# Two-layer trunk of pooling, convolution, gated linear attention and feed-forward

A Trainium2 kernel in Tile, and a series of changes to it. Each change is traced through the code, then its result is given.

The kernel keeps the activations `x` as eight feature tiles of 128 partitions by 512 tokens and runs a pooling and convolution mixer, a gated linear attention mixer and two feed-forward blocks over them. The float32 operands of the projections are split into a high and a low `F32R` part, and `accumulate` forms three passes of matmuls in one PSUM bank; parts of the products use a seven-product block scheme built by `seven_weights`. Weights stream by DMA into the tags "raw" and "sum", are split on ScalarE and VectorE, and are consumed by TensorE, for the most part in the order of timed events given to `at`. Tile makes every semaphore and hands out slots per tag, while the `after` and `tick` counters place small pieces of work between matmuls. At the end `last` sums squares per tile, applies the `fin` gains, forms the reciprocal root per token and stores the result in two token halves.

## The inputs

The reference program's inputs, by name, type and shape:

~~~text
x: float32 [1, 512, 1024]
mix_norm: float32 [2, 1024]
ffn_norm: float32 [2, 1024]
ab_w_in: float32 [1, 1024, 2048]
pool_w: float32 [1, 4, 128, 128]
pool_b: float32 [1, 512]
pool_scale: float32 [1, 512]
sc_conv_w: float32 [1, 3, 512]
sc_conv_b: float32 [1, 512]
ab_w_out: float32 [1, 1024, 1024]
gla_w_in: float32 [1, 1024, 3088]
gla_w_g2: float32 [1, 16, 512]
gla_b_g: float32 [1, 512]
gla_norm: float32 [1, 256]
gla_w_out: float32 [1, 1024, 1024]
ffn_w_up: float32 [2, 1024, 5632]
ffn_conv_w: float32 [2, 3, 2816]
ffn_conv_b: float32 [2, 2816]
ffn_w_down: float32 [2, 2816, 1024]
final_norm: float32 [1024]
~~~

## The kernel

This version passes the check below. Parts that the changes do not touch are left out, as marked.

~~~python
from contextlib import ExitStack
import concourse.bass as bass
import concourse.tile as tile
from concourse import mybir
from concourse._compat import with_exitstack
F32 = mybir.dt.float32
F32R = mybir.dt.float32r
I32 = mybir.dt.int32
RSQRT_BITS = float(0x5F3759DF)
AF = mybir.ActivationFunctionType
ALU = mybir.AluOpType
P = 128
T = 512
D = 1024
KD = D // P
DFF = 2816
NF = DFF // P
WINDOWS = (2, 4, 8, 16)
CHUNK = 64
NCH = T // CHUNK
NTT = T // P
HEADS = 4
EPS = 1e-6
VG = 1040
RANK = 16
STACK = 96
VG_COLS = (272, 256, 256, 256)
VG_K = ((3, 3, 2), (4, 4), (4, 4), (4, 4))
WBLK = 1024
WPITCH = WBLK + 64
SKEW = 19
VG_SKEW = 48
NBIG = 41
NSIDE = 8
AHEAD = 1
H = T // 2
HK = KD // 2
QUARTER = HK * P
TILE_ORDER = (0, 4, 1, 5, 2, 6, 3, 7)
UNIT = 1.364
MM = 0.2272
PAIR = 7 * UNIT
PLAIN = 8 * UNIT
NORM = 0.46
PE_AT = {"p1": 0, "p2": 1, "p6": 3, "p5": 5, "p7": 6, "p4": 9, "p3": 11}
LEFT = {
# ... lines 47 to 49 left out
DOWN_SEVEN = ("p1", "p2", "p6", "p5", "p7", "p3", "p4")
PE_AT_FIRST = {"p1": 0, "p2": 1, "p3": 2, "p6": 3, "p5": 4, "p7": 7, "p4": 9}
PE_AT_LAST = {"p1": 0, "p2": 1, "p6": 3, "p5": 5, "p7": 6, "p3": 7, "p4": 8}
NPLAIN = NF - KD
DOWN_K = (7, 7)
DOWN_AT = (0, 7)
NDOWN = 6
COLS = {}
_n = 0
for _name, _w in (
    ("mix0", 8), ("mix1", 8), ("ffn0", 8), ("ffn1", 8), ("fin", 8),
    ("pool_b", 4), ("pool_scale", 4), ("sc_w", 12), ("sc_b", 4),
    ("b_g", 4), ("gnorm", 2),
    ("fw0", 66), ("fw1", 66), ("fb0", 22), ("fb1", 22),
):
    COLS[_name] = _n
    _n += _w
NCOLS = _n
@with_exitstack
def trunk_kernel(ctx, tc, xT, cols, gain0, w_lead, w_ab, w_pool, w_abo, w_vg, w_qk, w_r, w_g2, w_go, w_up, w_dn, w_ds, out):
    nc = tc.nc
    V, S, G, PE = nc.vector, nc.scalar, nc.gpsimd, nc.tensor
    cp = ctx.enter_context(tc.tile_pool(name="cp", bufs=1))
    big = ctx.enter_context(tc.tile_pool(name="big", bufs=NBIG))
    wp = ctx.enter_context(tc.tile_pool(name="wp", bufs=3))
    wsp = ctx.enter_context(tc.tile_pool(name="wsp", bufs=4))
    hp = ctx.enter_context(tc.tile_pool(name="hp", bufs=2))
    sp = ctx.enter_context(tc.tile_pool(name="sp", bufs=2))
    ps = ctx.enter_context(tc.tile_pool(name="ps", bufs=8, space=bass.MemoryType.PSUM))
    def slot(dt=F32, name="s"):
        return big.tile([P, T], dt, tag="s", name=name)
    stage = {}
    def open_stage(name, bufs=NSIDE):
        if "stack" in stage:
            stage["stack"].close()
        stage["stack"] = ctx.enter_context(ExitStack())
        stage[name] = stage["stack"].enter_context(tc.tile_pool(name=name, bufs=bufs))
    def side(dt=F32, name="s"):
        return stage["side"].tile([P, T], dt, tag="s", name=name)
    open_stage("side")
    def half(name):
        return hp.tile([P, H], F32, tag="h", name=name)
    def bank(name="ps"):
        return ps.tile([P, T], F32, tag="ps", name=name)
    xall = cp.tile([P, KD * T], F32, tag="x", name="xall")
    x3 = xall.rearrange("p (k t) -> p k t", k=KD)
    x = [xall[:, k * T : (k + 1) * T] for k in range(KD)]
    xh = [cp.tile([P, T], F32R, tag=f"xh{k}", name=f"xh{k}") for k in range(KD)]
    xl = [cp.tile([P, T], F32R, tag=f"xl{k}", name=f"xl{k}") for k in range(KD)]
    colt = cp.tile([P, NCOLS], F32, tag="cols", name="colt")
    def col(name, i=0):
        c = COLS[name] + i
        return colt[:, c : c + 1]
    gains = cp.tile([P, KD], F32, tag="gains", name="gains")
    lead = []
    def lead_load(k0, k1):
        raw = wp.tile([P, WBLK], F32, tag="raw", name="raw_lead")[:, : (k1 - k0) * T]
        for c in (slice(0, 2 * P), slice(2 * P, T)) if k0 == 0 else (slice(0, (k1 - k0) * T),):
            nc.sync.dma_start(raw[:, c], w_lead[:, k0 * T + c.start : k0 * T + c.stop])
        lead.append((raw, k0, k1))
    def x_load(k):
        nc.sync.dma_start(x[k], xT[k * P : (k + 1) * P, :])
    nc.scalar.dma_start(gains, gain0)
    x_load(0)
    lead_load(0, 1)
# ... lines 115 to 124 left out
    x_load(7)
    nc.sync.dma_start(colt, cols)
    cp.tile([P, 32], F32, tag="gap", name="gap")
    ones = cp.tile([P, P], F32, tag="ones", name="ones")
    V.memset(ones, 1.0)
    ones_r = cp.tile([P, P], F32R, tag="ones_r", name="ones_r")
    V.tensor_copy(ones_r, ones)
    warm_in = sp.tile([P, 1], F32, tag="warm", name="warm_in", bufs=1)
    S.activation(warm_in, ones[:, 0:1], AF.Abs_reciprocal_sqrt)
    warm = ps.tile([P, T], F32, tag="ps", name="warm")
    def warm_up(n):
        for i in range(n):
            PE.matmul(warm[:, :P], ones, ones, start=True, stop=True)
    warm_up(8)
    eps_t = cp.tile([P, 1], F32, tag="eps", name="eps_t")
    V.memset(eps_t, EPS)
    half3 = cp.tile([P, 1], F32, tag="half3", name="half3")
    V.memset(half3, 1.5)
    ident = cp.tile([P, P], F32, tag="ident", name="ident")
    G.memset(ident, 1.0)
    G.affine_select(ident, ident, [[-1, P]], ALU.is_equal, 0.0, base=0, channel_multiplier=1)
    inv = cp.tile([P, 16], F32, tag="inv", name="inv")
    for t in range(16):
        G.memset(inv[:, t : t + 1], 1.0 / (t + 1))
    def f32(ap):
        return ap.bitcast(F32)
    def split(hi, lo, src):
        S.activation(hi, src, AF.Copy)
        V.tensor_tensor(lo, src, f32(hi), ALU.subtract)
    def down_blocks():
        yield from ((j, k0, kt) for k0, kt in zip(DOWN_AT, DOWN_K) for j in range(4))
        yield from ((j, k0, kt) for j in range(4, KD) for k0, kt in zip(DOWN_AT, DOWN_K))
    def weight_order():
        for j in range(4):
            for b in (4 + j, 8 + j, j):
                yield w_ab[b], KD, P
        for j in TILE_ORDER:
            yield w_abo[j], KD, P
        for l in range(2):
            for j, k0, kt in down_blocks():
                yield w_dn[l, j, :, k0 * P : (k0 + kt) * P], kt, P, SKEW * (l == 1 and j == KD - 1)
            if l == 0:
                off = 0
                for n, ks in zip(VG_COLS, VG_K):
                    for kt in ks:
                        yield w_vg[:, off : off + kt * n], kt, n, VG_SKEW
                        off += kt * n
                for j in TILE_ORDER:
                    yield w_go[j], KD, P
    NBLOCKS = sum(1 for _ in weight_order())
    order = weight_order()
# ... lines 176 to 178 left out
    def fetch_steps():
        src, kt, n, *skew = next(order)
        fetched[0] += 1
        m = kt * n
        h0 = skew[0] if skew else 0
        raw = wp.tile([P, WBLK], F32, tag="raw", name="raw")[:, :m]
        loads.append(nc.sync.dma_start(raw, src).ins)
        parts = []
        def high():
            parts.append(wsp.tile([P, WPITCH], F32R, tag="hi", name="hi")[:, h0 : h0 + m])
            S.activation(parts[0], raw, AF.Copy)
        def low():
            parts.append(wsp.tile([P, WPITCH], F32R, tag="lo", name="lo")[:, h0 : h0 + m])
            V.tensor_tensor(parts[1], raw, f32(parts[0]), ALU.subtract)
            ready.append([t.rearrange("p (k n) -> p k n", k=kt) for t in parts])
        return high, low
    def fetch():
        high, low = fetch_steps()
        high()
        low()
    def ensure(n):
        while fetched[0] < n:
            fetch()
    def weights():
        while len(ready) <= AHEAD and fetched[0] < NBLOCKS:
            fetch()
        return ready.pop(0)
    pending = []
    done = [0]
    def after(n, fn):
        pending.append((done[0] + n, fn))
    def tick():
        done[0] += 1
        due = [p for p in pending if p[0] <= done[0]]
        for p in due:
            pending.remove(p)
        for p in due:
            p[1]()
    def accumulate(out, wh, wl, ah, al, first=True, last=True, step=None, cut=0, loose=False, each=None):
        n = len(ah)
        if cut:
            accumulate(out, wh, wl, ah[:cut], al[:cut], first, False)
            accumulate(out, wh[:, cut:, :], wl[:, cut:, :], ah[cut:], al[cut:], False, last)
            return
        for i, (w, a) in enumerate(((wh, ah), (wh, al), (wl, ah))):
            for k in range(n):
                PE.matmul(
                    out, w[:, k, :], a[k], start=first and i == 0 and k == 0, stop=last and i == 2 and k == n - 1,
                    skip_group_check=loose,
                )
                if each:
                    each()
            if step:
                step()
    def project(rhs_h, rhs_l, fl, advance=True, cut=0):
        h, l = weights()
        o = bank(fl)
        accumulate(o, h, l, rhs_h, rhs_l, cut=cut)
        if advance:
            tick()
        return o
    def pre_split(k, gname):
        done = S.activation(xh[k], x[k], AF.Copy, scale=col(gname, k))
        V.scalar_tensor_tensor(xl[k], x[k], col(gname, k), f32(xh[k]), ALU.mult, ALU.subtract)
        return done.ins
    def square_acc(k, acc, ts=slice(0, T)):
        if k == 0 and ts.start == 0:
            S.activation(acc[:, ts], x[0][:, ts], AF.Square)
            return
        sq = slot(name="sq")
        S.activation(sq[:, ts], x[k][:, ts], AF.Square)
        V.tensor_tensor(acc[:, ts], acc[:, ts], sq[:, ts], ALU.add)
    def rsqrt_small(dst, ssum, n, width, between=None):
        v = sp.tile([P, n], F32, tag=f"v{n}", name="v")
        V.tensor_scalar(v, ssum, 1.0 / width, EPS, ALU.mult, ALU.add)
        y = sp.tile([P, n], F32, tag=f"y{n}", name="y")
        S.activation(y, ssum, AF.Abs_reciprocal_sqrt, bias=eps_t, scale=1.0 / width)
        if between:
            between()
        t = sp.tile([P, n], F32, tag=f"t{n}", name="t")
        V.tensor_tensor(t, y, v, ALU.mult)
        V.scalar_tensor_tensor(t, t, -0.5, y, ALU.mult, ALU.mult)
        V.scalar_tensor_tensor(dst, t, 1.5, y, ALU.add, ALU.mult)
    def norm_wide(acc, width, name="rs"):
        ah, al = slot(F32R, "nh"), slot(F32R, "nl")
        y, t, rs = slot(name="ny"), slot(name="nt"), slot(name=name)
        b = []
        def totals():
            b.append(bank("ss"))
            PE.matmul(b[0], ones_r, ah, start=True, stop=False)
            PE.matmul(b[0], ones_r, al, start=False, stop=True)
        return rs, (
            lambda: S.activation(ah, acc, AF.Copy),
            lambda: V.tensor_tensor(al, acc, f32(ah), ALU.subtract),
            totals,
            lambda: S.activation(y, b[0], AF.Abs_reciprocal_sqrt, bias=eps_t, scale=1.0 / width),
            lambda: S.activation(t, y, AF.Square),
            lambda: V.scalar_tensor_tensor(t, b[0], width * EPS, t, ALU.add, ALU.mult),
            lambda: S.activation(t, t, AF.Identity, bias=half3, scale=-0.5 / width),
            lambda: V.tensor_tensor(rs, t, y, ALU.mult),
        )
    def spread_small(y, n):
        b = bank("bc")[:, : n * P]
        for c in range(n):
            PE.matmul(
                b[:, c * P : (c + 1) * P], y[:, c : c + 1].broadcast_to([P, P]), ident, start=True, stop=True
            )
        return b
    def sums(acc, c0=0, n=NTT):
        b = bank("ss")
        for c in range(n):
            PE.matmul(b[:, c : c + 1], acc[:, (c0 + c) * P : (c0 + c + 1) * P], ones[:, 0:1], start=True, stop=True)
        return b
    def norm_rows(acc, first, second):
        y4 = sp.tile([P, NTT], F32, tag="y4", name="y4")
        rs = slot(name="rs")
        after(first, lambda: rsqrt_small(y4, sums(acc)[:, :NTT], NTT, D))
        after(second, lambda: S.activation(rs, spread_small(y4, NTT), AF.Copy))
        return y4, rs
# ... lines 298 to 308 left out
    def conv3(u, wname, bname, j, nj):
        tap = conv_steps(u, wname, bname, j, nj)
        return [tap(i) for i in range(3)][0]
# ... lines 312 to 317 left out
    def mix_parts(i, gname, minus_gain):
        m = {}
        def scale():
            m["x"] = slot(name="xg")
            S.activation(m["x"], x[i], AF.Copy, scale=col(gname, i))
# ... lines 323 to 349 left out
    def operands(mixed):
        def of_x(ks, ts):
            return [xh[k][:, ts] for k in ks], [xl[k][:, ts] for k in ks]
        def of_mix(n, ts):
            return [mixed[i][n][0][:, ts] for i in k1], [mixed[i][n][1][:, ts] for i in k1]
# ... lines 355 to 360 left out
    def at(t, fn):
        events.append((t, len(events), fn))
# ... lines 363 to 382 left out
    def seven_weights(src, base, pool, sums, behind=False, lead=None, later=0.0, begin=(26.0, 20.0, 15.4, 9.7), early=0.0):
        w = {}
        def load_sum():
            s31 = w["s31"] = stage[pool].tile([P, WBLK], F32, tag="sum", name="s31", bufs=sums)
            part = src[:, None, D : D + QUARTER].broadcast_to([P, 2, QUARTER])
            nc.sync.dma_start(s31.rearrange("p (a n) -> p a n", a=2), part)
        def add_sum():
            part = src.rearrange("p (a n) -> p a n", a=4)[:, 0:4:3, :]
            G.dma_start(w["s31"].rearrange("p (a n) -> p a n", a=2), part, accum_op=ALU.add)
        def load_left():
            w["raw", 0] = wp.tile([P, WBLK], F32, tag="raw", name="raw")
            nc.sync.dma_start(w["raw", 0], src[:, :D])
        def load_right():
            w["raw", 1] = wp.tile([P, WBLK], F32, tag="raw", name="raw")
            nc.sync.dma_start(w["raw", 1][:, QUARTER:], src[:, D + QUARTER :])
        def tiles(kind, wide):
            if wide:
                return wsp.tile([P, WPITCH], F32R, tag=kind, name=kind)[:, SKEW : SKEW + WBLK]
            tag, bufs = "s" + kind[0], 2 if pool == "up" else 1
            return stage[pool].tile([P, T + 64], F32R, tag=tag, name=tag, bufs=bufs)[:, SKEW : SKEW + T]
        def high(name, src, wide=True):
            h = tiles("hi", wide)
            S.activation(h, src(), AF.Copy)
            w[name] = (h, src)
        def low(name, wide=True):
            h, src = w[name]
            lo = tiles("lo", wide)
            V.tensor_tensor(lo, src(), f32(h), ALU.subtract)
            w[name] = (h, lo)
        def s2_sum():
            s2 = w["raw", 1][:, :QUARTER]
            V.scalar_tensor_tensor(
                s2, w["s31"][:, QUARTER:], -1.0, w["raw", 0][:, :QUARTER], ALU.mult, ALU.subtract
            )
        def s4_sum():
            s2 = w["raw", 1][:, :QUARTER]
            V.tensor_tensor(s2, w["raw", 0][:, QUARTER:], s2, ALU.subtract)
        def queued_sum():
            with tc.issue_after(loads[-1]):
                load_sum()
        at(base - begin[0], queued_sum if behind else load_sum)
        at(base - begin[1], add_sum)
        steps = (
            (lambda: high("a1", lambda: w["raw", 0])), (lambda: low("a1")), (lambda: high("s31p", lambda: w["s31"])),
            s2_sum, (lambda: high("s2", lambda: w["raw", 1][:, :QUARTER], False)), (lambda: low("s2", False)),
            s4_sum, (lambda: high("a2", lambda: w["raw", 1])), (lambda: low("s31p")), (lambda: low("a2")),
        )
        when = (-6.75, -4.35, -2.7, -2.4, -1.65, -0.95, -0.3, 1.55, 1.5, 3.3)
        if pool == "up":
            when = (*when[:7], *((2.2, 1.5, 4.4) if lead is not None else (0.4, 1.5, 3.3)))
        if pool == "gla":
            when = (-6.75, -4.35, -2.1, -1.6, -0.9, -0.2, 0.5, 4.4, 1.5, 5.3)
        if lead is not None and lead < 2:
            when = ((-9.5, -7.6, 2.6, -8.3, -7.0, -6.0, -5.3, -4.5, 4.3, -2.6), (-3.9, -1.9, -1.2, -2.4, -1.65, -0.95, -0.3, 2.4, 1.5, 4.6))[lead]
        at(base - (18.0 if lead == 0 else begin[2]), load_left)
        at(base - (13.0 if lead == 0 else begin[3]), load_right)
        for n, (t, step) in enumerate(zip(when, steps)):
            at(base + t + ((0, 0, 1.2, 1.2, 0.6, 0.6)[lead or 0] if 3 <= n <= 6 else later if n == 0 else 0.0) - (early if n < 7 else 0.0), step)
        return w
    def seven_product(w, b, ops, name, out, first, ts, only=None, low_last=False):
        if out not in b:
            b[out] = bank("st" + out)
# ... lines 445 to 456 left out
    def negated(gname, t):
        minus = sp.tile([P, HK], F32, tag="mg", name="minus_gain", bufs=1)
        at(t, lambda: V.tensor_scalar(minus, colt[:, COLS[gname] + HK : COLS[gname] + KD], -1.0, None, ALU.mult))
        return minus
    def mix_out(name, gname, acc, lead, fetched):
        mixed = [None] * HK
        tile = 3 * KD * MM
        t = start = -KD * tile
        minus = negated(gname, start)
        o, ends = {}, {}
        def part(n, ks, first, last):
            if first:
                o[n] = (bank(name), *ready.pop(0))
            out, h, lo = o[n]
            accumulate(out, h[:, ks, :], lo[:, ks, :], y_h[ks], y_l[ks], first, last, loose=True)
        for ks, first in ((slice(0, 6), True), (slice(6, KD), False)):
            for n in range(lead):
                at(t, lambda n=n, ks=ks, first=first: part(n, ks, first, not first))
                t += 3 * (ks.stop - ks.start) * MM
                ends[n] = t
        for n in range(lead, KD):
            at(t, lambda n=n: part(n, slice(0, KD), True, True))
            t += tile
            ends[n] = t
        for n in range(fetched, KD):
            t = start + n * tile
            block(t - 13.0, t - 10.0, t - 8.5)
        parts = [mix_parts(i, gname, minus) for i in range(HK)]
        sq = {}
        def outputs(n, j, e):
            def low():
                V.scalar_tensor_tensor(xl[j], x[j], col(gname, j), f32(xh[j]), ALU.mult, ALU.subtract)
            def square():
                sq[n] = acc if n == 0 else slot(name="sq")
                S.activation(sq[n], x[j], AF.Square)
                if 0 < n < KD - 1 and n != 2:
                    G.dma_start(acc if n % 2 else sq[2], sq[n], accum_op=ALU.add)
            def add_square():
                V.tensor_tensor(acc, acc, sq[2], ALU.add)
                V.tensor_tensor(acc, acc, sq[n], ALU.add)
            at(e + 0.1, lambda: V.tensor_tensor(x[j], o[n][0], x[j], ALU.add))
            at(e + 0.9, lambda: S.activation(xh[j], x[j], AF.Copy, scale=col(gname, j)))
            if j < HK:
                at(e + 1.6, parts[j][0])
                at(e + 2.3, square)
                at(e + 1.8, low)
                at(e + 3.0, parts[j][1])
            else:
                _, _, sums, high, split_low = parts[j - HK]
                def done():
                    mixed[j - HK] = split_low()
                at(e + 1.0, sums)
                at(e + 1.9, low)
                at(e + 2.0, high)
                at(e + 3.2, done)
                at(e + 3.3, square)
                if n == KD - 1:
                    at(e + 5.6, add_square)
        for n, j in enumerate(TILE_ORDER):
            outputs(n, j, ends[n])
        return mixed
    def ffn(l, acc, mixed, finish, ahead, halves_last=False):
# ... lines 519 to 526 left out
            def gelu():
                S.activation(q["a"], q["a"], AF.Gelu)
                ms[j] = q["a"]
# ... lines 530 to 533 left out
        def seven(j, base):
# ... lines 535 to 540 left out
            def keep(dst):
                S.activation(dst, b["x"][:, :H], AF.Copy)
            def keep_p1():
                q["k"] = slot(name="kk")
                keep(q["k"][:, lo_t])
# ... lines 546 to 551 left out
            def u_scaled():
                V.tensor_tensor(q["u"], q["u"], rs, ALU.mult)
# ... lines 554 to 556 left out
            ):
# ... lines 558 to 562 left out
                for i in range(3) if j == 0 and name in ("p2", "p3") else (None,):
                    wait = 1.5 * UNIT if (name, i) == ("p2", 2) else (i or 0) * UNIT / 3
                    at(t + wait, lambda a=(name, out, first, ts, i, j == 0 and name in ("p2", "p3")): product(*a))
            late = UNIT + NORM if j == 0 else 0.0
            at(base + 1.45, keep_p1)
# ... lines 568 to 580 left out
        def split_m():
            j = len(mh)
            pool = stage["dn"] if j < NDOWN // 2 else big
            mh.append(pool.tile([P, T], F32R, tag="s", name="mh"))
            ml.append(pool.tile([P, T], F32R, tag="s", name="ml"))
            split(mh[j], ml[j], ms[j])
        mixed_m = {}
        def mix_m(i, t):
            def low_part():
# ... lines 590 to 592 left out
                mixed_m["p1", i] = h, lo
                split(h, lo, ms[NPLAIN + i][:, lo_t])
            def right_part():
                h, lo = slot(F32R, "bh"), slot(F32R, "bl")
                split(h, lo, ms[NPLAIN + HK + i])
                mixed_m["p2", i] = h[:, lo_t], lo[:, lo_t]
                mixed_m["p3", i] = h[:, hi_t], lo[:, hi_t]
            def sums():
                m1, m2 = ms[NPLAIN + i], ms[NPLAIN + HK + i]
                V.tensor_tensor(m1[:, lo_t], m1[:, lo_t], m1[:, hi_t], ALU.subtract)
                V.tensor_tensor(m1[:, hi_t], m2[:, hi_t], m1[:, hi_t], ALU.subtract)
                V.tensor_tensor(m2[:, hi_t], m1[:, lo_t], m2[:, hi_t], ALU.add)
                V.tensor_tensor(m2[:, lo_t], m2[:, hi_t], m2[:, lo_t], ALU.subtract)
            def ta_part():
                split(xh[i], xl[i], ms[NPLAIN + i])
                mixed_m["p5", i] = xh[i][:, lo_t], xl[i][:, lo_t]
                mixed_m["p7", i] = xh[i][:, hi_t], xl[i][:, hi_t]
            def tb_part():
                h, lo = xh[HK + i], xl[HK + i]
                split(h, lo, ms[NPLAIN + HK + i])
                mixed_m["p6", i] = h[:, hi_t], lo[:, hi_t]
                mixed_m["p4", i] = h[:, lo_t], lo[:, lo_t]
# ... lines 615 to 618 left out
            at(t + 4.0, tb_part)
        for t, part in zip((5.9, 6.3, 7.99 * UNIT, 11.5, 12.0, 12.7, 13.4, 14.1), norm):
            at(t, part)
        def gelu_table():
            ready_in = sp.tile([P, 1], F32, tag="warm", name="warm", bufs=1)
            S.activation(ready_in, f32(ones_r)[:, 0:1], AF.Gelu)
        at(16.9, gelu_table)
        seven(0, 0.0)
# ... lines 627 to 637 left out
        def down(j, k0, kt):
            h, lo = ready.pop(0)
            first = j not in o
            if j not in o:
                o[j] = bank("dn")
            accumulate(o[j], h, lo, mh[k0 : k0 + kt], ml[k0 : k0 + kt], first, k0 + kt == NPLAIN, loose=True)
        def down_half(half, k0, kt):
            if half == 0:
                late[k0] = ready.pop(0)
            h, lo = late[k0]
            ts = slice(half * H, half * H + H)
            if k0 == 0:
                o["half"] = bank("dn")
            accumulate(
                o["half"][:, :H], h, lo,
                [m[:, ts] for m in mh[k0 : k0 + kt]], [m[:, ts] for m in ml[k0 : k0 + kt]],
                k0 == 0, k0 + kt == NPLAIN, each=tick,
            )
        def down_seven(p, base):
            w = seven_weights(w_ds[l, p], base, "dn", 2)
            b, q = {}, {}
            def product(name):
                if not ops:
                    for n in LEFT:
                        ops[n] = lambda n=n: ([mixed_m[n, i][0] for i in k1], [mixed_m[n, i][1] for i in k1])
                b["yz"] = o.get(2 * p)
                out, first, ts = {
                    "p1": ("x", True, lo_t), "p2": ("yz", False, lo_t), "p6": ("x", False, lo_t),
                    "p5": ("z", True, lo_t), "p7": ("x", False, lo_t), "p3": ("yz", False, hi_t),
                    "p4": ("x", False, lo_t),
                }[name]
                seven_product(w, b, ops, name, out, first, ts)
            def keep(tile, ts):
                if tile not in q:
                    q[tile] = slot(name=tile)
                S.activation(q[tile][:, ts], b["x"][:, lo_t], AF.Copy)
            def add_p5(tile):
                V.tensor_tensor(q[tile][:, hi_t], b["z"][:, lo_t], q[tile][:, hi_t], ALU.add)
            for n, name in enumerate(DOWN_SEVEN):
                at(base + n * UNIT, lambda name=name: product(name))
            at(base + 1 * UNIT + 0.1, lambda: keep("kk", lo_t))
            at(base + 3 * UNIT + 0.1, lambda: keep("kk", hi_t))
            at(base + 4 * UNIT + 0.2, lambda: add_p5("kk"))
            at(base + 5 * UNIT + 0.1, lambda: keep("uu", hi_t))
            at(base + 5 * UNIT + 0.6, lambda: add_p5("uu"))
            at(base + 7 * UNIT + 0.1, lambda: keep("uu", lo_t))
            return q
        def add_x(j, out, ts=slice(0, T)):
            V.tensor_tensor(out, out, rs[:, ts], ALU.mult)
            V.tensor_tensor(x[j][:, ts], out, x[j][:, ts], ALU.add)
        def add_left(p):
            kk = parts[p]["kk"]
            V.tensor_tensor(kk, o[2 * p], kk, ALU.add)
            add_x(2 * p, kk)
        def add_right(p):
# ... lines 693 to 703 left out
        def plain_down(j):
            nonlocal t
            while blocks and (blocks[0][0] == j or (j == 0 and blocks[0][0] < 4)):
                jj, k0, kt = blocks.pop(0)
                first = t < base + 9.5 * UNIT
                block(t - 16.0, t - (9.3 if first else 6.0), t - (7.0 if first else 4.5))
                if halves_last and jj == KD - 1:
                    at(t, lambda a=(0, k0, kt): down_half(*a))
                    t += 1.5 * kt * MM
# ... lines 713 to 719 left out
        def done_left(p):
            at(t + 0.3, lambda: add_left(p))
            at(t + 2.3, lambda: finish(2 * p))
        def done_right(p, t):
            at(t, lambda: add_right(p))
            at(t + 2.4, lambda: finish(2 * p + 1))
# ... lines 726 to 753 left out
    def lead_split(n):
        raw, k0, k1 = lead[n]
        hi = wsp.tile([P, WPITCH], F32R, tag="hi", name="hi_lead")[:, : (k1 - k0) * T]
        lo = wsp.tile([P, WPITCH], F32R, tag="lo", name="lo_lead")[:, : (k1 - k0) * T]
# ... lines 758 to 766 left out
    def lead_x(k):
        S.activation(xh[k], x[k], AF.Copy, scale=gains[:, k : k + 1])
        V.scalar_tensor_tensor(xl[k], x[k], gains[:, k : k + 1], f32(xh[k]), ALU.mult, ALU.subtract)
# ... lines 770 to 800 left out
        def first_norm():
            for step in norm.pop() if norm else ():
                step()
# ... lines 804 to 833 left out
    pw_raw = wp.tile([P, WBLK], F32, tag="raw", name="raw_pw")[:, : 4 * P]
# ... lines 835 to 877 left out
    def v_tile(c):
        return slot(name="vt") if c == NTT - 1 else stage["gla"].tile([P, T], F32, tag="v", name="vt", bufs=NSIDE - 2)
    vtok = [[v_tile(c) for _ in range(2)] for c in range(NTT)]
    gl = [sp.tile([P, STACK], F32, tag="gl", name="gl", bufs=4) for _ in range(NTT)]
    for c in range(NTT):
        G.memset(gl[c], 0.0)
    def vcols(c, a, n):
        return vtok[c][a // T][:, a % T : a % T + n]
    y4 = sp.tile([P, NTT], F32, tag="y4", name="y4")
    y4n = sp.tile([P, NTT], F32, tag="y4", name="y4n")
# ... lines 888 to 895 left out
    def g2_split():
        S.activation(g2, g2_raw, AF.Copy)
        V.tensor_tensor(g2[64:STACK, :], g2_raw[64:STACK, :], f32(g2[64:STACK, :]), ALU.subtract)
# ... lines 899 to 909 left out
    def gate_sizes(h):
        e = heads[h]["e"] = slot(name="e")
        S.activation(e, heads[h]["z"], AF.Abs)
    def log_gate(h):
        e = heads[h]["e"]
        S.activation(e, e, AF.Exp, scale=-1.0)
    def log_gate2(h):
        e = heads[h]["e"]
        S.activation(e, e, AF.Ln, bias=1.0)
# ... lines 919 to 933 left out
    def decays2(h):
        enb = heads[h]["enb"] = slot(name="enb")
        S.activation(enb, heads[h]["bc"], AF.Exp, scale=-1.0 / 16.0)
# ... lines 937 to 963 left out
    def pairs(ap, odd):
        return ap.rearrange("p (a b c) -> p a b c", a=NTT, b=2)[:, :, odd, :]
    wide = [P, NTT, CHUNK]
    def last_decay(q, odd):
        return pairs(q["eb"], odd)[:, :, CHUNK - 1 : CHUNK]
# ... lines 969 to 978 left out
    def keys2(h):
# ... lines 980 to 984 left out
        dec = q["dec"] = sp.tile([P, NTT], F32, tag="dec", name="dec", bufs=4)
# ... lines 986 to 1033 left out
    def out_norm(h, t, root=2.2):
        q = heads[h]
        small = {}
        def squares():
            two = [slot(name="ot") for _ in range(2)]
            q["ot"] = [two[p // 2][:, p % 2 * 256 : p % 2 * 256 + 256] for p in range(NTT)]
            small["s"] = sp.tile([P, NTT], F32, tag="os", name="os")
# ... lines 1041 to 1044 left out
        def mean():
            small["v"] = sp.tile([P, NTT], F32, tag="v4", name="v")
            V.tensor_scalar(small["v"], small["s"], 1.0 / 256, EPS, ALU.mult, ALU.add)
        def factor():
            r = sp.tile([P, NTT], F32, tag="t4", name="t")
            y = sp.tile([P, NTT], F32, tag="oy", name="oy")
            f = q["f"] = sp.tile([P, NTT], F32, tag="of", name="of")
# ... lines 1052 to 1056 left out
            V.tensor_tensor(f, y, y4, ALU.mult)
        def scale():
            for p in range(NTT):
                S.activation(q["ot"][p], q["o"][p], AF.Copy, scale=q["f"][:, p : p + 1])
# ... lines 1061 to 1072 left out
        def gate():
            V.scalar_tensor_tensor(sil[i], heads[h]["yt"][e], col("gnorm", e), sil[i], ALU.mult, ALU.mult)
        def high():
            y_h[i] = slot(F32R, "yh")
            S.activation(y_h[i], sil[i], AF.Copy)
        def low():
            y_l[i] = slot(F32R, "yl")
            V.tensor_tensor(y_l[i], sil[i], f32(y_h[i]), ALU.subtract)
# ... lines 1081 to 1085 left out
        def done():
            mixed[i] = low()
# ... lines 1088 to 1096 left out
    def next_block(lead=13.0, high=8.0, low=6.6):
        block(t - lead, t - high, t - low)
# ... lines 1099 to 1130 left out
    def settle(b, out):
        b[out] = bank("st" + out)
        PE.matmul(b[out][:, : P // 2], ones, ones[:, : P // 2], start=True, stop=True, skip_group_check=True)
    def pair(src, kind, h, between=None, early=0.0, begin=(26.0, 20.0, 15.4, 9.7), calm=None):
        nonlocal t
        w = seven_weights(src[h], t, "gla", 2, begin=[b + (early if i > 1 else 0.0) for i, b in enumerate(begin)], early=early)
# ... lines 1137 to 1152 left out
        def add_p5(tile):
            V.tensor_tensor(q[tile][:, hi_t], b["z"][:, lo_t], q[tile][:, hi_t], ALU.add)
# ... lines 1155 to 1158 left out
        def right_done():
            heads[h]["k"] = q["k"]
        def left_scaled():
            V.tensor_tensor(q["r"], q["r"], rs, ALU.mult)
        def right_scaled():
            V.scalar_tensor_tensor(q["n"], q["n"], -1.0, rs, ALU.mult, ALU.mult)
        def silu(i, tile):
            sil[2 * h + i] = q[tile]
            S.activation(q[tile], q[tile], AF.Silu)
# ... lines 1168 to 1190 left out
    def head_keys(h, d=0.0):
        at(t + d, lambda: keys(h))
        at(t + d + 2.4, lambda: keys2(h))
# ... lines 1194 to 1197 left out
    def head_kv(h):
        then(1.3, lambda: kv(h))
        at(t + 0.1, lambda: states(h))
    def head_out(h, root=2.2):
        then(3.0, lambda: outputs(h))
        out_norm(h, t + 0.1, root)
    def head_rows(h):
        then(0.9, lambda: rows(h))
# ... lines 1206 to 1209 left out
    def head_gates(h, d, split):
        for e in range(2):
            out_gate(h, e, t + d + 0.75 * e, split)
    gates_of(0, t - 4.0)
    pair(w_qk, "qk", 0, calm=0)
    head_keys(0, 0.2)
    gates_of(1, t - 4.0)
    at(t + 4.0, lambda: log_gate3(3))
    pair(w_qk, "qk", 1)
    head_keys(1, 0.2)
    gates_of(2, t - 3.0)
    head_scores(0)
    pair(w_qk, "qk", 2, {3: (lambda: head_kv(0),)}, 1.6, (17.5, 12.5, 13.5, 9.0))
    head_keys(2, 0.2)
    gates_of(3, t - 5.0)
    head_out(0, 4.5)
    head_scores(1)
    pair(w_qk, "qk", 3, {3: (lambda: head_kv(1),)}, 4.6)
    head_keys(3, 0.2)
    head_out(1)
    head_scores(2)
    pair(w_r, "r", 0, {3: (lambda: head_kv(2),)}, 4.6)
    head_out(2)
    head_scores(3)
    pair(w_r, "r", 1, {3: (lambda: head_rows(0), lambda: head_kv(3))}, 4.6)
    head_gates(0, -1.0, 1.5)
    head_rows(1)
    head_out(3, 2.6)
    pair(w_r, "r", 2, early=3.4)
    head_gates(1, 4.5, 1.5)
    pair(w_r, "r", 3, {1: (lambda: head_rows(2),), 5: (lambda: head_rows(3),)}, 1.2, (20.0, 14.5, 13.0, 9.0), 1)
    head_gates(2, -5.0, 1.5)
    head_gates(3, 3.0, 1.5)
    for i in range(2):
        block(t - 9.5 + 2.5 * i, t - 6.0 + 3.5 * i, t - 4.8 + 4.0 * i)
    run_plan()
    acc = slot(name="acc")
    open_stage("up")
    ready_in = sp.tile([P, 1], F32, tag="warm", name="warm", bufs=1)
    tc.keep_in_program_order(S.activation(ready_in, ones[:, 0:1], AF.Abs_reciprocal_sqrt))
    mixed = mix_out("go", "ffn1", acc, 2, 2)
    squares = []
    first_out = out[0]
    second_out = out[1].rearrange("(t a) b -> t (a b)", a=KD // 2)
    tokens = []
    def last(j, half=None):
        if not squares:
            squares.append(slot(name="acc"))
        acc = squares[0]
        if half is None:
            square_acc(j, acc)
            S.activation(x[j], x[j], AF.Copy, scale=col("fin", j))
            if j == KD - 2:
                table = sp.tile([P, 1], F32, tag="warm", name="warm", bufs=1)
                S.activation(table, ones[:, 0:1], AF.Abs_reciprocal_sqrt)
            return
        ts = slice(half * 256, half * 256 + 256)
        sq = slot(name="sq")[:, :256]
        S.activation(sq, x[j][:, ts], AF.Square)
        y2 = sp.tile([P, 2], F32, tag="y2", name="y2")
        b = []
        def part(i, t):
            if not b:
                b.append(bank("ss"))
            for c in range(2):
                PE.matmul(
                    b[0][:, c : c + 1], t[:, c * P : (c + 1) * P], ones[:, 0:1],
                    start=i == 0 and c == 0, stop=i == 1, skip_group_check=True,
                )
        def root():
            y = sp.tile([P, 2], F32, tag="v2", name="y")
            t = sp.tile([P, 2], F32, tag="t2", name="t")
            S.activation(y, b[0][:, :2], AF.Abs_reciprocal_sqrt, bias=eps_t, scale=1.0 / D)
            V.scalar_tensor_tensor(t, b[0][:, :2], D * EPS, y, ALU.add, ALU.mult)
            V.scalar_tensor_tensor(t, t, -0.5 / D, y, ALU.mult, ALU.mult)
            V.scalar_tensor_tensor(y2, t, 1.5, y, ALU.add, ALU.mult)
        if half == 0:
            S.activation(x[j][:, ts], x[j][:, ts], AF.Copy, scale=col("fin", j))
            def both():
                part(0, acc[:, ts])
                part(1, sq)
                root()
            def spread():
                tokens.append(spread_small(y2, 2))
                scale_first((0, 2, 4))
            after(14, both)
            after(25, spread)
            return
        xf = slot(name="xf")[:, :256]
        V.tensor_scalar(xf, x[j][:, ts], col("fin", j), None, ALU.mult)
        scale_first((6,))
        to = [[bank("to") for e in range(2)] for c in range(2)]
        def turn(k):
            for c in range(2):
                at = ts.start + c * P
                src = xf[:, c * P : (c + 1) * P] if k == j else x[k][:, at : at + P]
                PE.transpose(to[c][k // 4][:, k % 4 * P : k % 4 * P + P], src, ident)
        for k in range(5):
            turn(k)
        part(0, acc[:, ts])
        part(1, sq)
        for k in range(5, KD):
            turn(k)
        root()
        for c in range(2):
            res = [slot(name="res") for e in range(2)]
            S.activation(res[0], to[c][0], AF.Copy, scale=y2[:, c : c + 1])
            V.tensor_scalar(res[1], to[c][1], y2[:, c : c + 1], None, ALU.mult)
            for e in range(2):
                queue = nc.scalar if c and e else nc.sync
                queue.dma_start(second_out[c * P : (c + 1) * P, e * T : (e + 1) * T], res[e])
    def scale_first(ks):
        ts, b = slice(0, 256), tokens[0]
        for k in ks:
            o3 = x3[:, k : k + 2, ts]
            V.tensor_tensor(o3, o3, b[:, None, :256].broadcast_to([P, 2, 256]), ALU.mult)
            nc.sync.dma_start(first_out[k * P : (k + 2) * P, :].rearrange("(a p) t -> p a t", p=P), o3)
    ffn(1, acc, mixed, last, 0, True)
_OUTS = [((2, D, T // 2), "float32")]
def _blocks(w, n):
    k = w.shape[0] // P
    b = w.shape[1] // n
    return w.reshape(k, P, b, n).transpose(2, 1, 0, 3).reshape(b, P, k * n)
def kernel(**inputs):
    import numpy as np
    import concourse.bacc as _bacc
    from concourse.bass_utils import run_bass_kernel_spmd as _run
    a = {k: np.asarray(v) for k, v in inputs.items()}
    def chunks(v):
        return v.reshape(-1, P).T
    cols = np.concatenate(
        [chunks(a["mix_norm"][0]), chunks(a["mix_norm"][1]), chunks(a["ffn_norm"][0]), chunks(a["ffn_norm"][1]),
         chunks(a["final_norm"]), chunks(a["pool_b"][0]), chunks(a["pool_scale"][0]),
         chunks(a["sc_conv_w"][0]), chunks(a["sc_conv_b"][0]), chunks(a["gla_b_g"][0]), chunks(a["gla_norm"][0]),
# ... lines 1344 to 1346 left out
    gw = a["gla_w_in"][0]
    vg = np.concatenate([gw[:, 1024:1280], gw[:, 3072:3088], gw[:, 1280:2048]], axis=1).reshape(KD, P, VG)
    parts, c0 = [], 0
    for n, ks in zip(VG_COLS, VG_K):
        k0 = 0
        for kt in ks:
            parts.append(vg[k0 : k0 + kt, :, c0 : c0 + n].transpose(1, 0, 2).reshape(P, kt * n))
            k0 += kt
        c0 += n
    g2 = np.zeros((STACK, T), a["gla_w_g2"].dtype)
    for i in range(3):
        g2[32 * i : 32 * i + RANK] = a["gla_w_g2"][0]
    up = []
    for l in range(2):
        b = _blocks(a["ffn_w_up"][l], P)
        up.append(np.concatenate([b[NF:], b[:NF]], axis=2))
    host = {
        "xT": a["x"][0].T,
        "cols": cols,
        "gain0": chunks(a["mix_norm"][0]),
        "w_lead": a["ab_w_in"][0][:, : 4 * P].reshape(KD, P, 4 * P).transpose(1, 0, 2).reshape(P, KD * 4 * P),
        "w_ab": _blocks(a["ab_w_in"][0][:, 4 * P :], P),
        "w_pool": a["pool_w"][0].transpose(1, 0, 2).reshape(P, 4 * P),
        "w_abo": _blocks(a["ab_w_out"][0], P),
        "w_vg": np.concatenate(parts, axis=1),
        "w_qk": np.concatenate([_blocks(gw[:, :512], P), _blocks(gw[:, 512:1024], P)], axis=2),
        "w_r": _blocks(gw[:, 2048:3072], P).reshape(HEADS, 2, P, D).transpose(0, 2, 1, 3).reshape(HEADS, P, 2 * D),
        "w_g2": g2,
        "w_go": _blocks(a["gla_w_out"][0], P),
        "w_up": np.stack(up),
        "w_dn": np.stack([_blocks(a["ffn_w_down"][l][: NPLAIN * P], P) for l in range(2)]),
        "w_ds": np.stack([
            _blocks(a["ffn_w_down"][l][NPLAIN * P :], P).reshape(KD // 2, 2, P, D).transpose(0, 2, 1, 3).reshape(KD // 2, P, 2 * D)
            for l in range(2)
        ]),
    }
    nc = _bacc.Bacc("TRN2", target_bir_lowering=False, num_devices=1)
    arrays, args = {}, []
    for name, v in host.items():
        v = np.ascontiguousarray(v)
        arrays[f"in_{name}"] = v
        args.append(nc.dram_tensor(f"in_{name}", v.shape, mybir.dt.from_np(v.dtype), kind="ExternalInput").ap())
    for i, (shape, dtype) in enumerate(_OUTS):
        dt = mybir.dt.from_np(np.dtype(dtype))
        args.append(nc.dram_tensor(f"out_{i}", shape, dt, kind="ExternalOutput").ap())
    with tile.TileContext(nc) as tc:
        trunk_kernel(tc, *args)
    r = _run(nc, [arrays], core_ids=[0])
    o = r.results[0]["out_0"]
    return np.concatenate([o[0].T, o[1].reshape(T // 2, D)])[None]
~~~

## The check

Each version is built for the chip and then run in the instruction-level simulator with its race detector on. The run must end, and the outputs must be finite and agree with the reference within bounds. A version can fail by a data race (a PSUM bank conflict among them), a semaphore race, a deadlock, NaN or inf, wrong values, a read of memory that it has not written, or a refusal by the build. The simulator fills memory that was never written with NaN and refuses most reads of bytes that still belong to an earlier tile. Tile gives a tile its slot at its first write; tiles of one tag take their slots in the order in which the code first writes them, while other ready work may be reordered; a deadlock over slots is found when the kernel is built.

## Change 1, to the kernel above

~~~diff
--- before.py
+++ after.py
@@ -214,7 +214,7 @@
             pending.remove(p)
         for p in due:
             p[1]()
-    def accumulate(out, wh, wl, ah, al, first=True, last=True, step=None, cut=0, loose=False, each=None):
+    def accumulate(out, wh, wl, ah, al, first=True, last=True, step=None, cut=0, loose=False):
         n = len(ah)
         if cut:
             accumulate(out, wh, wl, ah[:cut], al[:cut], first, False)
@@ -226,8 +226,6 @@
                     out, w[:, k, :], a[k], start=first and i == 0 and k == 0, stop=last and i == 2 and k == n - 1,
                     skip_group_check=loose,
                 )
-                if each:
-                    each()
             if step:
                 step()
     def project(rhs_h, rhs_l, fl, advance=True, cut=0):
@@ -651,7 +649,7 @@
             accumulate(
                 o["half"][:, :H], h, lo,
                 [m[:, ts] for m in mh[k0 : k0 + kt]], [m[:, ts] for m in ml[k0 : k0 + kt]],
-                k0 == 0, k0 + kt == NPLAIN, each=tick,
+                k0 == 0, k0 + kt == NPLAIN, step=tick,
             )
         def down_seven(p, base):
             w = seven_weights(w_ds[l, p], base, "dn", 2)
@@ -1277,12 +1275,7 @@
                     start=i == 0 and c == 0, stop=i == 1, skip_group_check=True,
                 )
         def root():
-            y = sp.tile([P, 2], F32, tag="v2", name="y")
-            t = sp.tile([P, 2], F32, tag="t2", name="t")
-            S.activation(y, b[0][:, :2], AF.Abs_reciprocal_sqrt, bias=eps_t, scale=1.0 / D)
-            V.scalar_tensor_tensor(t, b[0][:, :2], D * EPS, y, ALU.add, ALU.mult)
-            V.scalar_tensor_tensor(t, t, -0.5 / D, y, ALU.mult, ALU.mult)
-            V.scalar_tensor_tensor(y2, t, 1.5, y, ALU.add, ALU.mult)
+            rsqrt_small(y2, b[0][:, :2], 2, D)
         if half == 0:
             S.activation(x[j][:, ts], x[j][:, ts], AF.Copy, scale=col("fin", j))
             def both():
@@ -1292,8 +1285,8 @@
             def spread():
                 tokens.append(spread_small(y2, 2))
                 scale_first((0, 2, 4))
-            after(14, both)
-            after(25, spread)
+            after(2, both)
+            after(4, spread)
             return
         xf = slot(name="xf")[:, :256]
         V.tensor_scalar(xf, x[j][:, ts], col("fin", j), None, ALU.mult)
~~~

The change drops `each` from `accumulate`, makes `down_half` tick once per pass, shortens the delays of `both` and `spread` to 2 and 4 ticks, and has `root` call `rsqrt_small`. Two things are to be checked: whether `tokens` is filled before `scale_first((6,))` reads it, and whether `y2` and the `y` inside `rsqrt_small`, both of tag "y2", get their slots without a circular wait.

`last` for half 0 registers `both` with a delay of 2 ticks and `spread` with 4. With `cut=0`, `accumulate` calls `step` once after each of its three passes. `DOWN_K = (7, 7)` gives the second half two `down_half` blocks, so 6 ticks. In the passing kernel one block gave 7 × 3 = 21 ticks, fewer than the old delay of 25, so both blocks lie between the two calls of `last`. Since 2 < 4 < 6, `y2` is made, `tokens` is filled, and only then does `scale_first((6,))` read `tokens[0]`.

Pool `sp` has `bufs=2`, and `rsqrt_small` with `n` equal to 2 gives its `y` the tag "y2". The first writes of that tag are `y`, `y2`, then `y`, `y2` of the second half. The first `y` is last read by the operation that writes the first `y2`, which frees its slot. The first `y2` is last read by the matmuls of `spread_small` at tick 4, which need nothing from the second half. Each third and fourth write therefore finds a slot whose readers come earlier, and no wait closes on itself.

Verdict: it passes the check.

Result: the version passed the check.

## Change 2, to the kernel above

~~~diff
--- before.py
+++ after.py
@@ -1256,14 +1256,12 @@
         if not squares:
             squares.append(slot(name="acc"))
         acc = squares[0]
+        ts = slice(0, T) if half is None else slice(half * 256, half * 256 + 256)
         if half is None:
             square_acc(j, acc)
-            S.activation(x[j], x[j], AF.Copy, scale=col("fin", j))
-            if j == KD - 2:
-                table = sp.tile([P, 1], F32, tag="warm", name="warm", bufs=1)
-                S.activation(table, ones[:, 0:1], AF.Abs_reciprocal_sqrt)
+            if j < KD - 2:
+                S.activation(x[j], x[j], AF.Copy, scale=col("fin", j))
             return
-        ts = slice(half * 256, half * 256 + 256)
         sq = slot(name="sq")[:, :256]
         S.activation(sq, x[j][:, ts], AF.Square)
         y2 = sp.tile([P, 2], F32, tag="y2", name="y2")
~~~

The change computes `ts` at the top of `last`, limits the whole-tile `col("fin", j)` scaling to `j < KD - 2`, and removes the dummy `Abs_reciprocal_sqrt` activation. Two things are to be checked: whether `root` still has its activation table loaded without the dummy, and whether every tile that `scale_first` and `turn` read has been multiplied by its `fin` gain.

`root` still issues `S.activation(y, b[0][:, :2], AF.Abs_reciprocal_sqrt, ...)`. The Trainium skill, "ScalarE: Activation LUTs", states that the back end puts a table load before every activation that needs one. The removed dummy only moved that load earlier and fed no other instruction, so the first place holds and `y2` keeps its value.

The whole-tile path now multiplies by `col("fin", j)` only when `j < KD - 2`, so tiles 0 to 5. The half path multiplies tile 7: half 0 scales `x[j][:, ts]` in place and half 1 forms `xf`. Tile 6 arrives through `finish(2 * p)` with `half` equal to `None`, and `KD - 2` is 6, so neither path scales it.

`scale_first((6,))` multiplies `x3[:, 6:8, ts]` by the token factor alone and stores it. `turn(6)` transposes the raw `x[6]` into column 256 of `to[c][1]`, which becomes column 512 + 256 = 768 of `second_out`. Features 768 to 895 of all 512 tokens therefore leave without their gain, and the values are wrong.

Verdict: it gives wrong values.

Result: the version gave wrong values.

~~~text
output 0 (1, 512, 1024): relative error 2.286e-01 (under 2e-2 is asked for); farthest at (0, 448, 780): -4.799963474273682 for -13.700583457946777
~~~

## Change 3, on top of change 1

~~~diff
--- before.py
+++ after.py
@@ -66,7 +66,7 @@
     _n += _w
 NCOLS = _n
 @with_exitstack
-def trunk_kernel(ctx, tc, xT, cols, gain0, w_lead, w_ab, w_pool, w_abo, w_vg, w_qk, w_r, w_g2, w_go, w_up, w_dn, w_ds, out):
+def trunk_kernel(ctx, tc, xT, cols, gain0, w_lead, w_ab, w_pool, w_abo, w_vg, w_qk, w_r, w_g2, w_go, w_up, w_dn, w_ds, outT):
     nc = tc.nc
     V, S, G, PE = nc.vector, nc.scalar, nc.gpsimd, nc.tensor
     cp = ctx.enter_context(tc.tile_pool(name="cp", bufs=1))
@@ -214,7 +214,7 @@
             pending.remove(p)
         for p in due:
             p[1]()
-    def accumulate(out, wh, wl, ah, al, first=True, last=True, step=None, cut=0, loose=False):
+    def accumulate(out, wh, wl, ah, al, first=True, last=True, step=None, cut=0, loose=False, each=None):
         n = len(ah)
         if cut:
             accumulate(out, wh, wl, ah[:cut], al[:cut], first, False)
@@ -1247,78 +1247,54 @@
     tc.keep_in_program_order(S.activation(ready_in, ones[:, 0:1], AF.Abs_reciprocal_sqrt))
     mixed = mix_out("go", "ffn1", acc, 2, 2)
     squares = []
-    first_out = out[0]
-    second_out = out[1].rearrange("(t a) b -> t (a b)", a=KD // 2)
-    tokens = []
     def last(j, half=None):
         if not squares:
             squares.append(slot(name="acc"))
         acc = squares[0]
+        ts = slice(0, T) if half is None else slice(half * 256, half * 256 + 256)
         if half is None:
             square_acc(j, acc)
-            S.activation(x[j], x[j], AF.Copy, scale=col("fin", j))
-            if j == KD - 2:
-                table = sp.tile([P, 1], F32, tag="warm", name="warm", bufs=1)
-                S.activation(table, ones[:, 0:1], AF.Abs_reciprocal_sqrt)
+            if j < KD - 2:
+                S.activation(x[j], x[j], AF.Copy, scale=col("fin", j))
             return
-        ts = slice(half * 256, half * 256 + 256)
         sq = slot(name="sq")[:, :256]
         S.activation(sq, x[j][:, ts], AF.Square)
         y2 = sp.tile([P, 2], F32, tag="y2", name="y2")
-        b = []
-        def part(i, t):
-            if not b:
-                b.append(bank("ss"))
-            for c in range(2):
-                PE.matmul(
-                    b[0][:, c : c + 1], t[:, c * P : (c + 1) * P], ones[:, 0:1],
-                    start=i == 0 and c == 0, stop=i == 1, skip_group_check=True,
-                )
-        def root():
-            rsqrt_small(y2, b[0][:, :2], 2, D)
-        if half == 0:
-            S.activation(x[j][:, ts], x[j][:, ts], AF.Copy, scale=col("fin", j))
-            def both():
-                part(0, acc[:, ts])
-                part(1, sq)
-                root()
-            def spread():
-                tokens.append(spread_small(y2, 2))
-                scale_first((0, 2, 4))
-            after(2, both)
-            after(4, spread)
-            return
-        xf = slot(name="xf")[:, :256]
-        V.tensor_scalar(xf, x[j][:, ts], col("fin", j), None, ALU.mult)
-        scale_first((6,))
-        to = [[bank("to") for e in range(2)] for c in range(2)]
-        def turn(k):
-            for c in range(2):
-                at = ts.start + c * P
-                src = xf[:, c * P : (c + 1) * P] if k == j else x[k][:, at : at + P]
-                PE.transpose(to[c][k // 4][:, k % 4 * P : k % 4 * P + P], src, ident)
-        for k in range(5):
-            turn(k)
-        part(0, acc[:, ts])
-        part(1, sq)
-        for k in range(5, KD):
-            turn(k)
-        root()
-        for c in range(2):
-            res = [slot(name="res") for e in range(2)]
-            S.activation(res[0], to[c][0], AF.Copy, scale=y2[:, c : c + 1])
-            V.tensor_scalar(res[1], to[c][1], y2[:, c : c + 1], None, ALU.mult)
-            for e in range(2):
-                queue = nc.scalar if c and e else nc.sync
-                queue.dma_start(second_out[c * P : (c + 1) * P, e * T : (e + 1) * T], res[e])
-    def scale_first(ks):
-        ts, b = slice(0, 256), tokens[0]
+        def one(between=None):
+            b = bank("ss")
+            for i, t in enumerate((acc[:, ts], sq)):
+                for c in range(2):
+                    PE.matmul(
+                        b[:, c : c + 1], t[:, c * P : (c + 1) * P], ones[:, 0:1],
+                        start=i == 0 and c == 0, stop=i == 1, skip_group_check=True,
+                    )
+            rsqrt_small(y2, b[:, :2], 2, D, between)
+        def two():
+            return ts, spread_small(y2, 2)
+        if half:
+            scale_out(*spread[0], (0, 2))
+            one(lambda: scale_out(*spread[0], (4,)))
+            scale_out(*spread[0], (6,))
+            scale_out(*two(), range(0, KD, 2))
+        else:
+            after(2, one)
+            after(4, lambda: spread.append(two()))
+    spread = []
+    def scale_out(ts, b, ks):
         for k in ks:
             o3 = x3[:, k : k + 2, ts]
-            V.tensor_tensor(o3, o3, b[:, None, :256].broadcast_to([P, 2, 256]), ALU.mult)
-            nc.sync.dma_start(first_out[k * P : (k + 2) * P, :].rearrange("(a p) t -> p a t", p=P), o3)
+            if k < KD - 2:
+                V.tensor_tensor(o3, o3, b[:, None, :].broadcast_to([P, 2, 256]), ALU.mult)
+            else:
+                for i in range(2):
+                    V.scalar_tensor_tensor(
+                        x[k + i][:, ts], x[k + i][:, ts], col("fin", k + i), b, ALU.mult, ALU.mult
+                    )
+            (nc.scalar if k % 4 and ts.start else nc.sync).dma_start(
+                outT[k * P : (k + 2) * P, ts].rearrange("(a p) t -> p a t", p=P), o3
+            )
     ffn(1, acc, mixed, last, 0, True)
-_OUTS = [((2, D, T // 2), "float32")]
+_OUTS = [((D, T), "float32")]
 def _blocks(w, n):
     k = w.shape[0] // P
     b = w.shape[1] // n
@@ -1386,4 +1362,4 @@
         trunk_kernel(tc, *args)
     r = _run(nc, [arrays], core_ids=[0])
     o = r.results[0]["out_0"]
-    return np.concatenate([o[0].T, o[1].reshape(T // 2, D)])[None]
+    return np.ascontiguousarray(o.T)[None]
~~~

The change writes both token halves feature-major to `outT` through `scale_out`, which replaces the transposes and `scale_first` and applies the `fin` gain to the last two tiles. Two things are to be checked: whether each `x[k]` half gets its `fin` gain exactly once before its store, and whether `spread[0]` is filled, with its bank still held, when the second half reads it.

In the whole-tile path `j < KD - 2` scales tiles 0 to 5 by `col("fin", j)`. The half path no longer multiplies tile 7. In `scale_out`, `k` equal to 0, 2 and 4 multiplies tiles 0 to 5 by `b` alone, while `k` equal to 6 gives tiles 6 and 7 both `col("fin", k + i)` and `b`. The first half is covered by `(0, 2)`, `(4,)` and `(6,)`, the second by `range(0, KD, 2)`, on disjoint `ts`. Every half of every tile gets one gain before the DMA that reads `o3`.

`down_half` passes `step=tick`, so the second half's two blocks give 2 × 3 = 6 ticks. `one` runs at 2 and writes `y2`; at 4 the lambda appends `(ts, bank)`, with `ts` from half 0. The half 1 call reads `spread[0]` after that.

Its bank is a `ps` slot, held until the `(6,)` call has read it. Beside it the half 1 call opens only two banks, "ss" in `one` and "bc" in `two`, out of 8. The readers of `spread[0]` precede the second "bc" write and need nothing from it, so no wait closes on itself.

Verdict: it passes the check.

Result: the version passed the check.

## Change 4, on top of change 1

~~~diff
--- before.py
+++ after.py
@@ -1275,7 +1275,12 @@
                     start=i == 0 and c == 0, stop=i == 1, skip_group_check=True,
                 )
         def root():
-            rsqrt_small(y2, b[0][:, :2], 2, D)
+            y = sp.tile([P, 2], F32, tag="v2", name="y")
+            t = sp.tile([P, 2], F32, tag="t2", name="t")
+            S.activation(y, b[0][:, :2], AF.Abs_reciprocal_sqrt, bias=eps_t, scale=1.0 / D)
+            V.scalar_tensor_tensor(t, b[0][:, :2], D * EPS, y, ALU.add, ALU.mult)
+            V.scalar_tensor_tensor(t, t, -0.5 / D, y, ALU.mult, ALU.mult)
+            V.scalar_tensor_tensor(y2, t, 1.5, y, ALU.add, ALU.mult)
         if half == 0:
             S.activation(x[j][:, ts], x[j][:, ts], AF.Copy, scale=col("fin", j))
             def both():
~~~

The change replaces the `rsqrt_small` call in `root` with one activation and three vector operations on tiles of tags "v2" and "t2". Two things are to be checked: whether the folded constants `D * EPS` and `-0.5 / D` give the same refined reciprocal root in `y2`, and whether the tiles of tags "y2", "v2" and "t2" get their slots in both halves without a circular wait.

Write S for the sum in `b[0][:, :2]`. The activation gives `y` = 1/sqrt(S/D + EPS), since `scale=1.0 / D` and `eps_t` holds `EPS`. The first vector operation gives `t` = (S + D·EPS)·y. The second gives (S + D·EPS)·(−0.5/D)·y², which is −0.5·(S/D + EPS)·y². The third gives `y2` = (t + 1.5)·y, one Newton step. `rsqrt_small` forms v = S/D + EPS first and then the same −0.5·v·y² and the same last line, so only rounding differs. Each operation takes one tensor from PSUM at most.

Pool `sp` has `bufs=2`. `root` runs once per half, and each run first writes one "v2", one "t2" and one "y2" tile. That is two tiles per tag over both halves against two slots. `y` no longer carries the tag "y2", so the two `y2` tiles are the only ones that `last` writes under it. The second half's tiles never need a slot of the first half's, and the readers of the first `y2` in `spread_small` depend on nothing later.

Verdict: it passes the check.

Result: the version passed the check.

## Change 5, on top of change 3

~~~diff
--- before.py
+++ after.py
@@ -214,7 +214,7 @@
             pending.remove(p)
         for p in due:
             p[1]()
-    def accumulate(out, wh, wl, ah, al, first=True, last=True, step=None, cut=0, loose=False, each=None):
+    def accumulate(out, wh, wl, ah, al, first=True, last=True, step=None, cut=0, loose=False):
         n = len(ah)
         if cut:
             accumulate(out, wh, wl, ah[:cut], al[:cut], first, False)
@@ -1251,12 +1251,14 @@
         if not squares:
             squares.append(slot(name="acc"))
         acc = squares[0]
-        ts = slice(0, T) if half is None else slice(half * 256, half * 256 + 256)
         if half is None:
             square_acc(j, acc)
-            if j < KD - 2:
-                S.activation(x[j], x[j], AF.Copy, scale=col("fin", j))
+            S.activation(x[j], x[j], AF.Copy, scale=col("fin", j))
+            if j == KD - 2:
+                table = sp.tile([P, 1], F32, tag="warm", name="warm", bufs=1)
+                S.activation(table, ones[:, 0:1], AF.Abs_reciprocal_sqrt)
             return
+        ts = slice(half * 256, half * 256 + 256)
         sq = slot(name="sq")[:, :256]
         S.activation(sq, x[j][:, ts], AF.Square)
         y2 = sp.tile([P, 2], F32, tag="y2", name="y2")
~~~

The change drops the unused `each` parameter, scales every whole tile in `last` by `col("fin", j)`, restores the dummy `Abs_reciprocal_sqrt` activation at `KD - 2`, and leaves `scale_out` as it was. Two things are to be checked: whether `table` can take the single "warm" slot after the tile of `gelu_table`, and whether `last` and `scale_out` together apply the `fin` gain exactly once to each `x[k]`.

Tag "warm" of `sp` has one slot. The tile that `gelu_table` allocates is touched by one instruction, its own `AF.Gelu` activation, so its release depends on that alone. `table` is first written later, in `last` at `j == KD - 2`, and finds the slot free after that activation. Nothing in `gelu_table` waits on `last`, so the first place holds. The dropped `each` has no caller, since `down_half` passes `step=tick`.

The whole-tile path now multiplies every tile it receives by `col("fin", j)`, tiles 0 to 6; tile 7 comes in halves and is not scaled there. `scale_out` with `k` below 6 multiplies by `b` alone, so tiles 0 to 5 carry one gain. With `k` equal to 6 it multiplies `x[6]` and `x[7]` by `col("fin", k + i)` and by `b`.

Tile 7 ends with one gain, but tile 6 ends with two: one from `last`, one from `scale_out`, in both token halves. Rows 6 × 128 = 768 to 895 of `outT` hold the gain squared, and the values are wrong.

Verdict: it gives wrong values.

Result: the version gave wrong values.

~~~text
output 0 (1, 512, 1024): relative error 6.519e-01 (under 2e-2 is asked for); farthest at (0, 448, 780): -39.1057014465332 for -13.700583457946777
~~~
